# A change to a kernel

A Trainium2 kernel in raw Bass. Each change is traced through the code before it is run; then its result is given, and at the end why.

## The inputs

From the reference program:

~~~python
D_MODEL = 1024
BATCH = 1
SEQ = 512
DEPTH = 1
CHUNK = 64
D_CONV = 1024
CONV_WIDTH = 3
HEAD_DIM = 64
N_HEADS = 16
D_ATT = N_HEADS * HEAD_DIM
Q_BLOCK = 128
N_GROUPS = 4
EXPERTS_PER_GROUP = 8
N_EXPERTS = N_GROUPS * EXPERTS_PER_GROUP
TOP_K = 2
D_EXPERT = 512
MOE_BLOCK = 256
EPS = 1e-6
SPLITS = (D_CONV, D_CONV, D_CONV, D_ATT, D_ATT, D_ATT, N_HEADS, D_MODEL, D_MODEL)
D_IN_PROJ = sum(SPLITS)
DEPTH_2 = 2
RMS_EPS = 1e-6
M_HEADS = 4
M_HEAD_DIM = D_MODEL // 4
M_WIDTH = M_HEADS * M_HEAD_DIM
CONV_K = 4
P_GROUPS = 4
P_WINDOWS = (2, 4, 8, 16)
P_GROUP_DIM = D_MODEL // 4
P_WIDTH = P_GROUPS * P_GROUP_DIM
A_IN = 3 * M_WIDTH + 2 * M_HEADS + 2 * P_WIDTH
A_OUT_IN = M_WIDTH + P_WIDTH
C_HEADS = 8
QK_NOPE = 128
QK_ROPE = 64
QK_HEAD = QK_NOPE + QK_ROPE
V_HEAD = 128
Q_LORA = 384
KV_LORA = 256
C_WIDTH = C_HEADS * V_HEAD
C_IN = Q_LORA + KV_LORA + QK_ROPE + C_WIDTH
ROPE_THETA = 10000.0
N_A = (DEPTH_2 + 1) // 2
N_C = DEPTH_2 // 2
_drawn_inputs = setup_inputs
def setup_inputs(seed=0):
    out = dict(first_inputs(seed))
    for name, value in second_inputs(seed + 1).items():
        if name != "x":
            out[name + "_2"] = value
    return out
def setup_inputs(seed=0):
    import zlib
    import numpy as np
    out = dict(_drawn_inputs(seed))
    spreads = {}
    factors = {'conv_b': 3.604,
     'a_norm_g_2': 2.745,
     'a_conv_b_2': 4.515,
     'a_head_norm_g_2': 7.774,
     'a_skip_2': 8.0,
     'c_norm_g_2': 8.0,
     'c_q_norm_g_2': 8.0,
     'c_kv_norm_g_2': 8.0,
     'c_qn_g_2': 8.0,
     'c_kn_g_2': 8.0}
    for name, (base, spread) in spreads.items():
        noise = np.random.default_rng([zlib.crc32(name.encode()), seed]).standard_normal(out[name].shape)
        drawn = base * np.exp(spread * noise) if base else spread * noise
        out[name] = __import__('jax').numpy.asarray(drawn.astype(out[name].dtype))
    for name, factor in factors.items():
        out[name] = (out[name] * factor).astype(out[name].dtype)
    return out
~~~

## The kernel

This version passes the check below. Parts that the changes do not touch are left out, as marked.

~~~python
from contextlib import ExitStack
import numpy as np
import concourse.bass as bass
from concourse import mybir
F32 = mybir.dt.float32
F32R = mybir.dt.float32r
BF16 = mybir.dt.bfloat16
I32 = mybir.dt.int32
ALU = mybir.AluOpType
ACT = mybir.ActivationFunctionType
AX_X = mybir.AxisListType.X
P = 128
SEQ = 512
D = 1024
# ... lines 15 to 22 left out
FC = FE // P
# ... lines 24 to 41 left out
BASE = 16512
SLICE = 8192
RINGS = 3
BIG = 16384
# ... lines 46 to 86 left out
    n, steps, before = H1 * TT, [], ("qk", 0)
    after = {("qk", j): ("qk", j + 1) if j == 6 else ("gatt", j // 2) if j % 2 else ("v1", (j + 1) // 2) for j in range(1, 7)}
# ... lines 89 to 125 left out
def outputs_in_order():
# ... lines 127 to 137 left out
    o += [("h2T", 1, TT - 1), ("logits", 0), ("ranks", 0), ("table", 0), ("table", 1)]
# ... lines 139 to 165 left out
def banks_of(order):
    beside = {key for _, _, done, _, _, _ in head_steps() for key in done}
    used, place, turn, dense = [0] * 8, {}, 0, 0
    for key in order:
# ... lines 170 to 187 left out
        elif key[0] == "logits":
# ... lines 189 to 198 left out
def build_kernel(nc, t):
    with ExitStack() as ctx:
# ... lines 201 to 209 left out
        turned = ctx.enter_context(nc.psum_tensor("turned", [P, 1024], F32))
        bank = [turned[:, 512 * (i // 3):512 * (i // 3) + 512] if i in (0, 3)
                else ctx.enter_context(nc.psum_tensor(f"bank{i}", [P, 512], F32)) for i in range(8)]
# ... lines 213 to 282 left out
        ring_down = [big("down0", 7, shape=(P, FC, D)), big("down1", 2, shape=(P, FC, D))]
        gate_lo = [big("gate_lo0", 4, F32R), big("gate_lo1", 0, F32R)]
        up_lo = [big("up_lo0", 5, F32R), big("up_lo1", 1, F32R)]
        down_lo = [big("down_lo0", 7, F32R, (P, FC, D)), big("down_lo1", 2, F32R, (P, FC, D))]
        gate_hi = big("gate_hi", 3, F32R)
        up_hi = at("up_hi", [P, KC, FE], F32R, BASE)
        down_hi = at("down_hi", [P, FC, D], F32R, BASE + BIG)
# ... lines 290 to 471 left out
        for (name, *ix), n in ((k, n) for k, n in slice_no.items()):
# ... lines 473 to 478 left out
            if (name, *ix) in half_turn:
                last_of[n] = ("half", half_turn[(name, *ix)])
# ... lines 481 to 484 left out
        def bank_of(key):
            return bank[place_of[key][0]]
        def open_bank(pe, key):
# ... lines 488 to 490 left out
            return bank[b]
        def until_made(eng, key):
            eng.wait_ge(results, order[key] + 1)
            return bank_of(key)
# ... lines 495 to 526 left out
        gathered = sem("gathered")
        scattered = sem("scattered")
        x_turned, gate_done, up_done, down_done, sums_done = (sem(n) for n in ("x_turned", "gate_done", "up_done", "down_done", "sums_done"))
        gate_hi_made, up_hi_made, down_hi_made = sem("gate_hi_made"), sem("up_hi_made"), sem("down_hi_made")
        gate_lo_made, up_lo_made, down_lo_made = sem("gate_lo_made"), sem("up_lo_made"), sem("down_lo_made")
        x_hi_made, x_lo_made, gate_out, up_out = sem("x_hi_made"), sem("x_lo_made"), sem("gate_out"), sem("up_out")
# ... lines 533 to 552 left out
        def _(sp):
            def load_slice(n):
                src, _, _ = slices[n]
                if n >= RINGS and n not in range(slices1, slices1 + RINGS):
                    key = last_of[n - RINGS]
                    if key[0] == "half":
                        sp.wait_ge(sem("half_used"), key[1])
                    else:
                        sp.wait_ge(results, order[key] + 1)
                if isinstance(src, tuple):
                    for b, part in enumerate(src):
                        sp.dma_start(ring_view(raw, n)[:, :, b * P:(b + 1) * P], part).then_inc(w_landed[n % RINGS], 16)
                else:
                    sp.dma_start(ring_view(raw, n), src).then_inc(w_landed[n % RINGS], 16)
            def load_expert(e, p):
                sp.dma_start(ring_gate[p][:, :, :], gate_src(e)).then_inc(gate_landed[p], 16)
                sp.dma_start(ring_up[p][:, :, :], up_src(e)).then_inc(up_landed[p], 16)
                sp.dma_start(ring_down[p][:, :, :], down_src(e)).then_inc(down_landed[p], 16)
            gate_src = lambda e: t["w_e_gate"][bass.ds(e, 1)].rearrange("e (p c) n -> p (e c) n", p=P)
            up_src = lambda e: t["w_e_up"][bass.ds(e, 1)].rearrange("e (p c) n -> p (e c) n", p=P)
            down_src = lambda e: t["w_e_down"][bass.ds(e, 1)].rearrange("e (c p) n -> p (e c) n", p=P)
            def next_gate(e, p):
                sp.wait_ge(gate_done, each(e, 1, 1))
                sp.dma_start(ring_gate[p][:, :, :], gate_src(each(e, 1, 2))).then_inc(gate_landed[p], 16)
            def next_up(e, p):
                sp.wait_ge(up_done, each(e, 1, 1))
                sp.dma_start(ring_up[p][:, :, :], up_src(each(e, 1, 2))).then_inc(up_landed[p], 16)
            def next_down(e, p):
                sp.wait_ge(down_done, each(e, 1, 1))
                sp.dma_start(ring_down[p][:, :, :], down_src(each(e, 1, 2))).then_inc(down_landed[p], 16)
            for tt in range(TT):
                sp.dma_start(x_tok[:, tt, :], x_v[:, tt, :]).then_inc(x_loaded[tt], 16)
            for n in range(slices1):
                if n == slice_no[("conv_out", 0)]:
                    g0 = VECS.index("norm_ffn_g") * KC
                    sp.dma_start(gain_dram.rearrange("(c p) o -> p c o", p=P), t["vecs"][:, g0:g0 + KC].unsqueeze(2),
                                 allow_slow_non_contiguous=True).then_inc(sem("gain_row_made"), 16)
                if n == slice_no[("mix_out", 0, 0)]:
                    until_taken(sp, ("OT1", KC - 1))
                    sp.dma_start(x1_tok[:, :, :], x_v).then_inc(x_back, 16)
                    sp.wait_ge(sem("gain_row_made"), 16)
                    sp.dma_start(g_ffn[:, :], gain_dram.rearrange("d o -> o d").to_broadcast([P, D])).then_inc(sem("g_ffn_loaded"), 16)
                load_slice(n)
            sp.dma_start(w_router[:, :, :], t["w_router"]).then_inc(router_loaded, 16)
            until_taken(sp, ("att_out", KC - 1))
            load_expert(0, 0)
            sp.wait_ge(results, order[("mix_out", 1, TT - 1)] + 1)
            sp.dma_start(ring_down[1][:, :, :], down_src(1)).then_inc(down_landed[1], 16)
            for tt in range(TT):
                sp.wait_ge(sem("h2_rows"), tt + 1)
                sp.dma_start(h2_dram[tt * P:(tt + 1) * P, :], h2g[:, tt, :]).then_inc(h2_stored, 16)
# ... lines 604 to 610 stand in the diff
            next_gate((None, 0), 0)
            next_up((None, 0), 0)
            with sp.Fori(0, NE // 2 - 2) as i:
                for k in range(2):
                    e, p = (i, 1 + k), (1 + k) % 2
                    next_gate(e, p)
                    next_up(e, p)
                    next_down(expert(e, -1), 1 - p)
            next_gate((None, NE - 3), 1)
            next_up((None, NE - 3), 1)
            next_down((None, NE - 4), 0)
            sp.wait_ge(gate_done, NE - 1)
            sp.dma_start(down_last[:, :, :], down_src(NE - 1)).then_inc(sem("last_down_landed"), 16)
            sp.wait_ge(up_done, NE)
            load_slice(slices1)
            load_slice(slices1 + 1)
            sp.wait_ge(down_done, NE - 1)
            load_slice(slices1 + 2)
            count, expert_of = over_values(sp)
            with sp.If(count > 0):
                with sp.Fori(0, OVF) as i:
                    with sp.If(count > i):
                        sp.wait_ge(sem("ovf_free"), i + 1)
                        e = expert_of(i)
                        sp.dma_start(ring_gate[0][:, :, :], gate_src(e)).then_inc(sem("ovf_gate"), 16)
                        sp.dma_start(ring_up[0][:, :, :], up_src(e)).then_inc(sem("ovf_up"), 16)
                        sp.dma_start(ring_down[0][:, :, :], down_src(e)).then_inc(sem("ovf_down"), 16)
            sp.wait_ge(moe_done, 1)
            y_v = y_dram[0:TOPK * SEQ, :].rearrange("(k t p) d -> k p t d", k=TOPK, p=P)
            for tt in TILES2:
                sp.dma_start(y1_tok[:, tt, :], y_v[0, :, tt, :]).then_inc(sem(f"y1_loaded{tt}"), 16)
                sp.dma_start(y2_tok[:, tt, :], y_v[1, :, tt, :]).then_inc(sem(f"y2_loaded{tt}"), 16)
            for tt in range(TT):
                sp.wait_ge(sem("x3_made"), tt + 1)
                sp.dma_start(x3_dram[tt * P:(tt + 1) * P, :], x1_tok[:, tt, :]).then_inc(x3_stored, 16)
            first3 = slice_no[("w_out2", 0, 0)]
            for n in range(slices1 + RINGS, n_slices):
                load_slice(n)
                if n == first3:
                    until_taken(sp, ("zp", KC - 1))
                    sp.wait_ge(x3_stored, 16 * TT)
                    sp.dma_start(x4_tok[:, :, :], tok_view(x3_dram)).then_inc(sem("x3_back"), 16)
# ... lines 653 to 661 left out
        def _(pool):
# ... lines 663 to 681 left out
            pool.wait_ge(results, order[("logits", 0)] + 1)
            def gather():
                pool.indirect_dma_start(out=xg[:, :], out_offset=None, in_=h2_dram,
                                        in_offset=bass.IndirectOffsetOnAxis(ap=get_row[:, :], axis=0),
                                        bounds_check=SEQ - 1, oob_is_err=False).then_inc(gathered, 16)
# ... lines 687 to 727 left out
            pool.wait_ge(gathered, 16 * (NE // 2 + 1))
# ... lines 729 to 779 left out
        def _(act):
# ... lines 781 to 888 left out
            for i, _, done, now, pt, _ in plan:
                for key, q in now:
                    split_piece(slice_no[key], q)
                if i is not None:
# ... lines 893 to 898 left out
                    took(nc.scalar.activation(p_t[i % 4][:, 0:keys], bank_of(("S1", i))[:, 0:keys], ACT.Exp,
# ... lines 900 to 917 left out
            def attention(n_items, S, PT, O, p_buf, pT_buf, bias_made, scale, among):
                for step_ in range(n_items + LAG):
# ... lines 920 to 927 left out
                    if 0 <= i < n_items:
# ... lines 929 to 935 left out
                        took(nc.scalar.activation(p_buf[i % 4][:, 0:keys], bank_of((S, i))[:, 0:keys], ACT.Exp,
# ... lines 937 to 969 left out
            def gate_high(e, p, half):
                if half == 0:
                    act.wait_ge(gate_done, each(e, 1))
                    act.wait_ge(gate_landed[p], each((e[0], e[1] - p), 8, 16))
                cs = slice(half * KC // 2, min(half * KC // 2 + KC // 2, SPLIT_KC))
                copy(gate_hi[:, cs, :], ring_gate[p][:, cs, :]).then_inc(gate_hi_made, 1)
            def up_high(e, p):
                act.wait_ge(up_done, each(e, 1))
                act.wait_ge(up_landed[p], each((e[0], e[1] - p), 8, 16))
                for half in range(2):
                    cs = slice(half * KC // 2, min(half * KC // 2 + KC // 2, SPLIT_KC))
                    copy(up_hi[:, cs, :], ring_up[p][:, cs, :]).then_inc(up_hi_made, 1)
            def down_high(e, p):
                act.wait_ge(down_done, each(e, 1))
                act.wait_ge(down_landed[p], each((e[0], e[1] - p), 8, 16))
                for half in range(2):
                    cs = slice(half * FC // 2, (half + 1) * FC // 2)
                    copy(down_hi[:, cs, :], ring_down[p][:, cs, :]).then_inc(down_hi_made, 1)
            def x_high(e, p):
                if p == 0:
                    act.wait_ge(x_turned, e[1] // 2 + 1 if e[0] is None else e[0] + (e[1] // 2 + 1))
                copy(xs[p][:, :, 0:CAP], turned_of(p)).then_inc(x_hi_made, 1)
            def silu(e):
                act.wait_ge(sums_done, each(e, 1, 1))
                nc.scalar.activation(sg[:, :, :], bank[1][:, 0:FC * CAP].rearrange("p (f c) -> p f c", f=FC), ACT.Silu)\
                    .then_inc(silu_made, 1)
            def hx_high(e):
                act.wait_ge(gated_made, each(e, 1, 1))
                copy(hxs[:, :, 0:CAP], hx[:, :, :]).then_inc(hx_hi_made, 1)
            def gate_copy(e):
                act.wait_ge(gate_done, each(e, 1, 1))
                copy(g_sb[:, :], bank[2][:, :]).then_inc(gate_out, 1)
            def up_copy(e):
                act.wait_ge(up_done, each(e, 1, 1))
                copy(u_sb[:, :], bank[4][:, :]).then_inc(up_out, 1)
            def y_lows(e):
                act.wait_ge(down_done, each(e, 1, 1))
                copy(y_low[:, 0:512], bank[6][CAP:2 * CAP, :])
                copy(y_low[:, 512:1024], bank[7][CAP:2 * CAP, :]).then_inc(y_low_made, 1)
            def period(e, p):
                silu(expert(e, -1))
                gate_high(expert(e, 1), 1 - p, 0)
                hx_high(expert(e, -1))
                gate_copy(e)
                x_high(expert(e, 1), 1 - p)
                gate_high(expert(e, 1), 1 - p, 1)
                up_copy(e)
                up_high(expert(e, 1), 1 - p)
                y_lows(expert(e, -1))
                down_high(e, p)
            gate_high((None, 0), 0, 0)
            gate_high((None, 0), 0, 1)
            up_high((None, 0), 0)
            down_high((None, 0), 0)
            for b in range(8):
# ... lines 1025 to 1033 stand in the diff
            with act.Fori(0, NE // 2 - 1) as i:
                for k in range(2):
                    period((i, 1 + k), (1 + k) % 2)
            last = (None, NE - 1)
            silu(expert(last, -1))
            gate_copy(last)
            act.wait_ge(gate_done, NE)
            act.wait_ge(sem("last_down_landed"), 16)
            for half in range(2):
                cs = slice(half * FC // 2, (half + 1) * FC // 2)
                copy(down_hi_last[:, cs, :], down_last[:, cs, :]).then_inc(down_hi_made, 1)
                if half == 0:
                    up_copy(last)
                    hx_high(expert(last, -1))
            silu(last)
            act.wait_ge(gated_made, NE)
            copy(hxs_last[:, :, 0:CAP], hx[:, :, :]).then_inc(hx_hi_made, 1)
            y_lows(expert(last, -1))
            split(slices1, n_slices)
            act.wait_ge(down_done, NE)
            act.wait_ge(y_made, NE - 1)
            copy(y_low[:, 0:512], bank[3][CAP:2 * CAP, :])
            copy(y_low[:, 512:1024], bank[5][CAP:2 * CAP, :]).then_inc(y_low_made, 1)
            count, _ = over_values(act)
            with act.If(count > 0):
                with act.Fori(0, OVF) as i:
                    with act.If(count > i):
                        act.wait_ge(sem("ovf_gate_made"), i + 1)
                        nc.scalar.activation(sg[:, :, :], bank[2][:, 0:FC * CAP].rearrange("p (f c) -> p f c", f=FC),
                                             ACT.Silu).then_inc(sem("ovf_silu"), 1)
                        act.wait_ge(sem("ovf_y_made"), i + 1)
                        copy(ys[0][:, 0:512], bank[6][0:CAP, :])
                        copy(ys[0][:, 512:1024], bank[7][0:CAP, :]).then_inc(sem("ovf_ys"), 1)
            step(nc.scalar.activation(mark[:, 3:4], const[:, C_ONE:C_ONE + 1], ACT.Sqrt))
            act.wait_ge(moe_done, 1)
            made = 0
            for tt in TILES2:
                made += 1
                act.wait_ge(sem("x2_made"), made)
                if tt == TILE_ON_PE:
                    squares(x2_psum[:, :], junk2[:, :], tt)
                else:
                    squares(x1_tok[:, tt, :], junk2[:, :], tt)
# ... lines 1077 to 1316 left out
        def _(pe):
# ... lines 1318 to 1348 left out
            def token_wide(name, n, cols, terms, ready=None, before={}, after=None, tile_ready=None, between={}):
                banks = [bank_of((name, n, tt)) for tt in range(TT)]
# ... lines 1351 to 1389 left out
            def idle_turns(out, n):
                for _ in range(n):
                    pe.transpose(out[:, 0:P], ident, ident)
# ... lines 1393 to 1421 left out
            idle_turns(bank[7], 27)
# ... lines 1423 to 1433 left out
            def dense_group(key, g):
                wh, wl = weights(slice_no[slice_of(key)]) if g == 0 else (ring_view(r, slice_no[slice_of(key)]) for r in (w_hi, w_lo))
                out = open_bank(pe, key) if g == 0 else bank_of(key)
# ... lines 1437 to 1489 left out
            def logits_of(tt):
                for h in range(2):
                    until_taken(pe, ("h2T", h, tt))
                out = open_bank(pe, ("logits", 0)) if tt == 0 else bank_of(("logits", 0))
                for c in range(KC):
                    ins = pe.matmul(out[:, tt * 36:(tt + 1) * 36], h2T[:, tt, c, :], w_router[:, c, :], start=c == 0, stop=c == KC - 1)
                return ins
            def after_mix(tt):
                if tt >= 1:
                    turn_x1(1, tt - 1)
                if tt == 2:
                    pe.wait_ge(sem("router_scaled"), 1)
                if tt >= 2:
                    logits_of(tt - 2)
            def turn_first():
                for tt in range(TT):
                    turn_x1(0, tt)
            mix_terms = [(mixT_hi, mixT_lo, 0), (mixT_hi, mixT_lo, 4)]
            token_wide("mix_out", 0, 512, mix_terms, chunk_taken("att_out"))
            token_wide("mix_out", 1, 512, mix_terms, before={1: turn_first}, after=after_mix)
            turn_x1(1, TT - 1)
            logits_of(TT - 2)
            logits_of(TT - 1).then_inc(results, 1)
            pe.wait_ge(sem("hots_made"), 1)
            out = open_bank(pe, ("ranks", 0))
            for tt in range(TT):
                for b in range(tt + 1):
                    pe.matmul(out[:, tt * NE:(tt + 1) * NE], up_b[:, :] if b == tt else ones_b[:, :],
                              hots[:, b, :, :].rearrange("p g e -> p (g e)"), start=b == 0, stop=b == tt)
            for b in range(TT):
                ins = pe.matmul(out[:, TT * NE:(TT + 1) * NE], ones_b[:, :], hots[:, b, :, :].rearrange("p g e -> p (g e)"),
                                start=b == 0, stop=b == TT - 1)
            ins.then_inc(results, 1)
            pe.wait_ge(sem("slots_made"), 1)
            out = open_bank(pe, ("table", 0))
            for q in range(TOPK * TT):
                ins = pe.matmul(out[0:CAP, 0:NE], hot_slot[:, q, :], hot_block[:, q, 0:NE], start=q == 0, stop=q == TOPK * TT - 1)
            ins.then_inc(results, 1)
            until_taken(pe, ("logits", 0))
            idle_turns(bank_of(("logits", 0)), 26)
            pe.wait_ge(sem("slots_made"), 2)
            out = open_bank(pe, ("table", 1))
# ... lines 1532 to 1537 stand in the diff
                rows = xg[:, :].rearrange("t (p c) -> t c p", c=KC)
                return pe.transpose(turned[:, c * P:(c + 1) * P], rows[:, c, :], ident)
            def turn_rows(done):
                rows = xg[0:CAP, :].rearrange("t (p c) -> t c p", c=KC)
                for c in range(KC):
                    ins = pe.transpose(bank[0][:, c * CAP:(c + 1) * CAP], rows[:, c, :], ident[0:CAP, 0:CAP])
                ins.then_inc(done, 1)
            def up_product(out, w, x, done):
                for f in range(FC):
                    for c in range(KC):
                        ins = pe.matmul(out[:, f * CAP:(f + 1) * CAP], w[:, c, f * P:(f + 1) * P], x[:, c, :],
                                        start=c == 0, stop=c == KC - 1)
                ins.then_inc(done, 1)
            def down_product(w, x, done):
                for a in range(2):
                    for f in range(FC):
                        ins = pe.matmul(bank[6 + a][0:CAP, :], x[:, f, :], w[:, f, a * 512:(a + 1) * 512],
                                        start=f == 0, stop=f == FC - 1)
                ins.then_inc(done, 1)
            def row_product(out, x, wh, wl, w, c, e, low_made):
                if c % (KC // 2) == 0:
                    pe.wait_ge(low_made, each(e, 2, 1 + c // (KC // 2)))
                if c >= SPLIT_KC:
                    return pe.matmul(out[:, :], x[:, c, :].bitcast(F32), w[:, c, :], start=False, stop=c == KC - 1)
                pe.matmul(out[:, :], x[:, c, :], wh[:, c, :], start=c == 0, stop=False)
                return pe.matmul(out[:, :], x[:, c, :], wl[:, c, :], start=False, stop=c == KC - 1)
            def both_halves(out, x, wh, wl, w, e, low_made, done):
                for c in range(KC):
                    ins = row_product(out, x, wh, wl, w, c, e, low_made)
                ins.then_inc(done, 1)
            def gate_waits(e, p):
                pe.wait_ge(gate_out, each(e, 1))
                pe.wait_ge(x_lo_made, each(e, 1, 1))
            def gate_product(e, p):
                gate_waits(e, p)
                both_halves(bank[2], xs[p], gate_hi, gate_lo[p], ring_gate[p], e, gate_lo_made, gate_done)
            def sum_waits(e):
                pe.wait_ge(gate_out, each(e, 1, 1))
                pe.wait_ge(up_out, each(e, 1, 1))
                pe.wait_ge(gated_made, each(e, 1))
            def sum_of(k):
                src, f = (g_sb, u_sb)[k // FC], k % FC
                return pe.matmul(bank[1][:, k * CAP:(k + 1) * CAP], src[:, f * P:(f + 1) * P], twice[:, :], start=True, stop=True)
# ... lines 1581 to 1585 left out
            def turn_waits(e):
                pe.wait_ge(x_lo_made, each(e, 1))
                pe.sem_inc(turn, 1)
                pe.wait_ge(gathered, each(e, 8, 16))
                pe.sem_inc(turn, 1)
            def gate_among(e, p, turn_next):
                gate_waits(e, p)
                for c in range(KC):
                    ins = row_product(bank[2], xs[p], gate_hi, gate_lo[p], ring_gate[p], c, e, gate_lo_made)
                    if c == KC - 1:
                        ins.then_inc(gate_done, 1)
                    if c == 1:
                        sum_waits(expert(e, -1))
                        if turn_next:
                            turn_waits(expert(e, 1))
                    if c % 2 == 1:
                        for k in (c - 1, c):
                            ins = sum_of(k)
                            if k == KC - 1:
                                ins.then_inc(sums_done, 1)
                        if turn_next:
                            for k in (c - 1, c):
                                ins = turn_pair(k)
                                if k == KC - 1:
                                    ins.then_inc(x_turned, 1)
            def down_both(e, p):
                pe.wait_ge(hx_lo_made, each(e, 1, 1))
                pe.wait_ge(y_made, each(e, 1))
                for f in range(FC):
                    if f % (FC // 2) == 0:
                        pe.wait_ge(down_lo_made, each(e, 2, 1 + f // (FC // 2)))
                    for w in (down_hi, down_lo[p]):
                        for a in range(2):
                            ins = pe.matmul(bank[6 + a][:, :], hxs[:, f, :], w[:, f, a * 512:(a + 1) * 512],
                                            start=f == 0 and w is down_hi, stop=f == FC - 1 and w is not down_hi)
                ins.then_inc(down_done, 1)
            def up_both(e, p):
                both_halves(bank[4], xs[p], up_hi, up_lo[p], ring_up[p], e, up_lo_made, up_done)
            def period(e, p):
                gate_among(e, p, turn_next=p == 1)
                up_both(e, p)
                down_both(expert(e, -1), 1 - p)
            pe.wait_ge(sem("routed"), 1)
            pe.wait_ge(gathered, 16)
# ... lines 1630 to 1635 stand in the diff
                for k in range(2):
                    period((i, 1 + k), (1 + k) % 2)
            last = (None, NE - 1)
            gate_among(last, 1, turn_next=False)
            up_both(last, 1)
            sums(last)
            down_both(expert(last, -1), 0)
            pe.wait_ge(hx_lo_made, NE)
            for f in range(FC):
                if f % (FC // 2) == 0:
                    pe.wait_ge(down_lo_made, 2 * (NE - 1) + 1 + f // (FC // 2))
                for w in (down_hi_last, down_lo_last):
                    for a in range(2):
                        ins = pe.matmul(bank[(3, 5)[a]][:, :], hxs_last[:, f, :], w[:, f, a * 512:(a + 1) * 512],
                                        start=f == 0 and w is down_hi_last, stop=f == FC - 1 and w is not down_hi_last)
            ins.then_inc(down_done, 1)
            count, _ = over_values(pe)
            with pe.If(count > 0):
                with pe.Fori(0, OVF) as i:
                    with pe.If(count > i):
                        pe.wait_ge(sem("ovf_x"), i * 16 + 16)
                        pe.sem_inc(turn, 1)
                        turn_rows(sem("ovf_turned"))
                        pe.wait_ge(sem("ovf_xt"), i + 1)
                        pe.wait_ge(sem("ovf_gate"), i * 16 + 16)
                        up_product(bank[2], ring_gate[0], xT, sem("ovf_gate_made"))
                        pe.wait_ge(sem("ovf_up"), i * 16 + 16)
                        up_product(bank[4], ring_up[0], xT, sem("ovf_up_made"))
                        pe.wait_ge(sem("ovf_hx"), i + 1)
                        pe.wait_ge(sem("ovf_down"), i * 16 + 16)
                        down_product(ring_down[0], hx, sem("ovf_y_made"))
            pe.wait_ge(moe_done, 1)
            idle_turns(bank[6], 22)
            for a in range(2):
                pe.matmul(bank[3 * a][:, :], ident, x1_tok[:, TILE_ON_PE, a * 512:(a + 1) * 512], start=True, stop=False)
            pe.wait_ge(sem("w_diag_made"), TOPK)
            pe.wait_ge(sem(f"y1_loaded{TILE_ON_PE}"), 16)
            for a in range(2):
                pe.matmul(bank[3 * a][:, :], w_diag[:, 0, :], y1_tok[:, TILE_ON_PE, a * 512:(a + 1) * 512], start=False, stop=False)
            pe.wait_ge(sem(f"y2_loaded{TILE_ON_PE}"), 16)
            for a in range(2):
                ins = pe.matmul(bank[3 * a][:, :], w_diag[:, 1, :], y2_tok[:, TILE_ON_PE, a * 512:(a + 1) * 512], start=False, stop=True)
            ins.then_inc(sem("x2_summed"), 1)
            pe.wait_ge(sem("x2_made"), 2 * TT - 2)
            idle_turns(bank[6], 24)
# ... lines 1681 to 1841 left out
        def _(dve):
# ... lines 1843 to 2087 left out
            src = until_made(dve, ("logits", 0))
            took(V.tensor_tensor(lg[:, :, :], src[:, 0:TT * 36].rearrange("p (t n) -> p t n", t=TT),
                                 rstd[:, 0:TT].unsqueeze(2).to_broadcast([P, TT, 36]), ALU.mult), ("logits", 0))
            until_taken(dve, ("logits", 0))
# ... lines 2092 to 2101 left out
                step(V.tensor_reduce(low, cand_, AX_X, ALU.min))
                step(V.tensor_tensor(one, over_t(back[:, 0:n], n), on_row(low, n), ALU.is_equal))
            g_top, low, g_val, top1, top2, dif, e2, den = (sm[:, k, 0:4] for k in range(8))
            step(V.tensor_reduce(g_top, lg_g, AX_X, ALU.max))
            first_of(lg_g, g_top, NG, cand_g[:, :, :], one_g[:, :, :], low)
            V.tensor_tensor(cand_g[:, :, :], lg_g, on_row(g_top, NG), ALU.subtract).then_inc(sem("router_e1"), 1)
            step(V.tensor_tensor(wide[:, :, :, :], lg_e, one_g[:, :, :].unsqueeze(3).to_broadcast([P, TT, NG, EPG]), ALU.mult))
            step(V.tensor_reduce(les[:, :, :], wide[:, :, :, :].rearrange("p t g e -> p t e g"), AX_X, ALU.add))
            step(V.tensor_reduce(top1, les[:, :, :], AX_X, ALU.max))
            first_of(les[:, :, :], top1, EPG, cand[:, :, :], one1[:, :, :], low)
            step(V.scalar_tensor_tensor(out=les2[:, :, :], in0=one1[:, :, :], scalar=MASKED, in1=les[:, :, :],
                                        op0=ALU.mult, op1=ALU.add))
            step(V.tensor_reduce(top2, les2[:, :, :], AX_X, ALU.max))
            first_of(les2[:, :, :], top2, EPG, cand[:, :, :], one2[:, :, :], low)
            for k, one in enumerate((one1, one2)):
                ins = V.tensor_tensor(hot[:, k, :, :, :], one[:, :, :].unsqueeze(2).to_broadcast([P, TT, NG, EPG]),
                                      one_g[:, :, :].unsqueeze(3).to_broadcast([P, TT, NG, EPG]), ALU.mult)
            step(ins)
            V.tensor_tensor(hots[:, :, :, :], hot[:, 0, :, :, :], hot[:, 1, :, :, :], ALU.add).then_inc(sem("hots_made"), 1)
            V.tensor_tensor(dif, top2, top1, ALU.subtract).then_inc(sem("router_e3"), 1)
            dve.wait_ge(sem("router_e2"), 1)
            step(V.memset(ones_e[:, :], 1.0))
            step(V.tensor_reduce(g_val, eg[:, :, :], AX_X, ALU.add))
            step(V.reciprocal(g_val, g_val))
            src = until_made(dve, ("ranks", 0))
            of_expert = hot[:, :, :, :, :].rearrange("p k t g e -> p k t (g e)")
            wide2 = hot_slot[:, :, 0:NE].rearrange("p (k t) e -> p k t e", k=TOPK)
            V.tensor_scalar(counts[:, 8:], src[:, TT * NE:(TT + 1) * NE], -1.0, None, ALU.add)
            step(V.tensor_tensor(wide2, of_expert, src[:, 0:TT * NE].rearrange("p (t e) -> p t e", t=TT).unsqueeze(1)
                                 .to_broadcast([P, TOPK, TT, NE]), ALU.mult))
            step(V.tensor_reduce(counts[:, 0:8], hot_slot[:, :, 0:NE], AX_X, ALU.add))
            step(V.tensor_scalar(blocks[:, :], counts[:, :], 1.0 / CAP, 0.5 / CAP - 0.5, ALU.mult, ALU.add))
            step(V.tensor_scalar(blocks[:, :], blocks[:, :], ROUNDER, None, ALU.add))
            took(V.tensor_scalar(blocks[:, :], blocks[:, :], -ROUNDER, None, ALU.add), ("ranks", 0))
            until_taken(dve, ("ranks", 0))
            def low_half(lo, raw_, hi, e, half, hi_made_, lo_made_):
                n = hi.shape[1] // 2
                cs = slice(half * n, min(half * n + n, SPLIT_KC))
                dve.wait_ge(hi_made_, each(e, 2, 1 + half))
                V.tensor_tensor(lo[:, cs, :], raw_[:, cs, :], hi[:, cs, :].bitcast(F32), ALU.subtract).then_inc(lo_made_, 1)
            def gate_low_half(e, p, half):
                low_half(gate_lo[p], ring_gate[p], gate_hi, e, half, gate_hi_made, gate_lo_made)
# ... lines 2144 to 2149 stand in the diff
            def down_low(e, p):
                for half in range(2):
                    low_half(down_lo[p], ring_down[p], down_hi, e, half, down_hi_made, down_lo_made)
            def x_low(e, p):
                dve.wait_ge(x_hi_made, each(e, 1, 1))
                V.tensor_tensor(xs[p][:, :, CAP:], turned_of(p),
                                xs[p][:, :, 0:CAP].bitcast(F32), ALU.subtract).then_inc(x_lo_made, 1)
            def gated(e):
                dve.wait_ge(silu_made, each(e, 1, 1))
                V.tensor_tensor(hx[:, :, :], sg[:, :, :], bank[1][:, FC * CAP:].rearrange("p (f c) -> p f c", f=FC), ALU.mult)\
                    .then_inc(gated_made, 1)
            def hx_low(e):
                dve.wait_ge(hx_hi_made, each(e, 1, 1))
                V.tensor_tensor(hxs[:, :, CAP:], hx[:, :, :], hxs[:, :, 0:CAP].bitcast(F32), ALU.subtract).then_inc(hx_lo_made, 1)
            def y_sum(e, p):
                dve.wait_ge(y_low_made, each(e, 1, 1))
                dve.wait_ge(scattered, each(e, 16, 16))
                for a in range(2):
                    ins = V.tensor_tensor(ys[p][:, a * 512:(a + 1) * 512], bank[6 + a][0:CAP, :], y_low[:, a * 512:(a + 1) * 512], ALU.add)
                ins.then_inc(y_made, 1)
            def period(e, p):
                gated(expert(e, -1))
                hx_low(expert(e, -1))
                gate_low_half(expert(e, 1), 1 - p, 0)
                x_low(expert(e, 1), 1 - p)
                gate_low_half(expert(e, 1), 1 - p, 1)
                up_low(expert(e, 1), 1 - p)
                y_sum(expert(e, -1), 1 - p)
                down_low(e, p)
            start, slot, low_row, high_row = (sm[:, k, :] for k in range(10, 14))
            row = const[:, C_ROW:C_SPARE]
            V.scalar_tensor_tensor(out=slot, in0=blocks[:, 0:8], scalar=-float(CAP), in1=counts[:, 0:8], op0=ALU.mult, op1=ALU.add)
            step(V.scalar_tensor_tensor(out=low_row, in0=blocks[:, 0:8], scalar=0.5, in1=row, op0=ALU.is_lt, op1=ALU.mult))
            V.tensor_tensor(hot_slot[:, :, :], over_q(iota, CAP), on_q(slot, CAP), ALU.is_equal)
            V.tensor_tensor(hot_block[:, :, 0:NE], of_expert.rearrange("p k t e -> p (k t) e"), on_q(low_row, NE), ALU.mult)\
                .then_inc(sem("slots_made"), 1)
            step(V.tensor_scalar(novf[:, :], blocks[:, 8:], 0.0, None, ALU.max))
            step(V.tensor_tensor_scan(incl[:, :], ones_e[:, :], novf[:, :], 0.0, ALU.mult, ALU.add))
            step(V.tensor_tensor(first[:, :], incl[:, :], novf[:, :], ALU.subtract))
            V.tensor_tensor(twice[:, :], ident[:, 0:CAP], ident[:, CAP:2 * CAP], ALU.add)
            src = until_made(dve, ("table", 0))
            step(V.tensor_scalar(slot_p[:, :], src[0:CAP, 0:2], -1.0, 0.0, ALU.add, ALU.max))
            step(V.tensor_scalar(slot_q[:, :], slot_p[:, :], float(SEQ), -float(SEQ), ALU.is_ge, ALU.mult))
            for x in range(2):
                V.tensor_tensor(get_row[half_rows(x), :], slot_q[:, x:x + 1], slot_p[:, x:x + 1], ALU.add).then_inc(sem("get_ready"), 1)
            took(V.tensor_scalar(slot_r[:, 0:NE], src[0:CAP, 0:NE], -1.0, None, ALU.add), ("table", 0))
            V.memset(mark[:, 6:7], 0.0).then_inc(sem("routed"), 1)
            gate_low_half((None, 0), 0, 0)
            step(V.tensor_tensor(starts_e[:, :, :].rearrange("p (k t) e -> p k t e", k=TOPK), of_expert,
                                 first[:, :].unsqueeze(1).unsqueeze(1).to_broadcast([P, TOPK, TT, NE]), ALU.mult))
            V.tensor_reduce(start, starts_e[:, :, :], AX_X, ALU.add)
            step(V.tensor_tensor(high_row, row, low_row, ALU.subtract))
            step(V.tensor_tensor(start, start, blocks[:, 0:8], ALU.add))
            step(V.tensor_tensor(hot_block[:, :, NE:], over_q(iota[:, 1:17], 16), on_q(start, 16), ALU.is_equal))
            V.tensor_tensor(hot_block[:, :, NE:], hot_block[:, :, NE:], on_q(high_row, 16), ALU.mult).then_inc(sem("slots_made"), 1)
            gate_low_half((None, 0), 0, 1)
            src = until_made(dve, ("table", 1))
            took(V.tensor_scalar(slot_r[:, NE:], src[0:CAP, 0:NBLK - NE], -1.0, None, ALU.add), ("table", 1))
            until_taken(dve, ("table", 1))
            step(V.tensor_scalar(slot_u[:, :], slot_r[:, :], 0.0, None, ALU.is_lt))
            step(V.scalar_tensor_tensor(out=slot_u[:, :], in0=slot_u[:, :], scalar=const[0:CAP, C_SPARE:C_SPARE + 1], in1=slot_r[:, :],
                                        op0=ALU.mult, op1=ALU.add))
            step(V.tensor_scalar(slot_g[:, :], slot_u[:, :], float(SEQ), None, ALU.is_ge))
            step(V.scalar_tensor_tensor(out=slot_g[:, :], in0=slot_g[:, :], scalar=-float(SEQ), in1=slot_u[:, :], op0=ALU.mult, op1=ALU.add))
            V.tensor_copy(table[:, :, 1], slot_u[:, :])
            V.tensor_copy(table[:, :, 0], slot_g[:, :]).then_inc(sem("table_made"), 1)
            dve.wait_ge(sem("router_e4"), 1)
            step(V.tensor_scalar(den, e2, 1.0, None, ALU.add))
            step(V.reciprocal(den, den))
            step(V.tensor_tensor(tok_w[:, 0, :], den, g_val, ALU.mult))
            step(V.tensor_tensor(tok_w[:, 1, :], tok_w[:, 0, :], e2, ALU.mult))
            x_low((None, 0), 0)
            step(V.tensor_tensor(ovt[:, :, :], incl[:, :].unsqueeze(1).to_broadcast([P, 16, NE]),
                                 iota[:, 0:16].unsqueeze(2).to_broadcast([P, 16, NE]), ALU.is_le))
            step(V.tensor_reduce(ovs[:, 0:16], ovt[:, :, :], AX_X, ALU.add))
            step(V.tensor_scalar(ovs[:, 0:16], ovs[:, 0:16], float(NE - 1), None, ALU.min))
# ... lines 2226 to 2234 stand in the diff
                    period((i, 1 + k), (1 + k) % 2)
            last = (None, NE - 1)
            gated(expert(last, -1))
            hx_low(expert(last, -1))
            low_half(down_lo_last, down_last, down_hi_last, last, 0, down_hi_made, down_lo_made)
            dve.wait_ge(hx_lo_made, NE - 1)
            gated(last)
            dve.wait_ge(hx_hi_made, NE)
            V.tensor_tensor(hxs_last[:, :, CAP:], hx[:, :, :], hxs_last[:, :, 0:CAP].bitcast(F32), ALU.subtract).then_inc(hx_lo_made, 1)
            low_half(down_lo_last, down_last, down_hi_last, last, 1, down_hi_made, down_lo_made)
            y_sum(expert(last, -1), 0)
            dve.wait_ge(y_low_made, NE)
            dve.wait_ge(scattered, 16 * NE)
            for a in range(2):
                ins = V.tensor_tensor(ys[1][:, a * 512:(a + 1) * 512], bank[(3, 5)[a]][0:CAP, :], y_low[:, a * 512:(a + 1) * 512], ALU.add)
            ins.then_inc(y_made, 1)
            count, _ = over_values(dve)
            with dve.If(count > 0):
                with dve.Fori(0, OVF) as i:
                    with dve.If(count > i):
                        dve.wait_ge(sem("ovf_turned"), i + 1)
                        V.tensor_copy(xT[:, :, :], bank[0][:, :].rearrange("p (c n) -> p c n", c=KC)).then_inc(sem("ovf_xt"), 1)
                        dve.wait_ge(sem("ovf_silu"), i + 1)
                        dve.wait_ge(sem("ovf_up_made"), i + 1)
                        V.tensor_tensor(hx[:, :, :], sg[:, :, :], bank[4][:, 0:FC * CAP].rearrange("p (f c) -> p f c", f=FC), ALU.mult)\
                            .then_inc(sem("ovf_hx"), 1)
            for q in range(TOPK):
                V.tensor_scalar(w_diag[:, q, :], ident, tok_w[:, q, TILE_ON_PE:TILE_ON_PE + 1], None, ALU.mult)\
                    .then_inc(sem("w_diag_made"), 1)
            dve.wait_ge(moe_done, 1)
            split(slices1, n_slices)
            made = 0
            for tt in TILES2:
                if tt == TILE_ON_PE:
                    dve.wait_ge(sem("x2_summed"), 1)
                    made += 1
                    V.tensor_tensor(x2g_tok[:, tt, :], x2_psum[:, :], gfin[:, :], ALU.mult).then_inc(sem("x2_made"), 1)
                    continue
                dve.wait_ge(sem(f"y1_loaded{tt}"), 16)
                step(V.scalar_tensor_tensor(out=x1_tok[:, tt, :], in0=y1_tok[:, tt, :], scalar=tok_w[:, 0, tt:tt + 1],
                                            in1=x1_tok[:, tt, :], op0=ALU.mult, op1=ALU.add))
                dve.wait_ge(sem(f"y2_loaded{tt}"), 16)
                made += 1
# ... lines 2278 to 2515 left out
            def rope_tables(k):
                for n, (c, half) in enumerate(((0, 0), (1, 1), (0, 1), (1, 0))):
                    ins = V.tensor_tensor(qtab[:, n, :, :], cs_t[:, c, :, :], bc(gr[:, k, half * HALF:(half + 1) * HALF]), ALU.mult)
# ... lines 2519 to 2655 left out
~~~

## The check

Each version is built for the chip and then run in the instruction-level simulator with its race detector on. The run must end, and the outputs must be finite and agree with the reference within bounds. A version can fail by a data race, a semaphore race, a deadlock, NaN or inf, wrong values, a read of memory that it has not written, or a refusal by the build. The simulator fills memory that was never written with NaN and refuses most reads of bytes that still belong to an earlier tile.

## Change 1, to the kernel above

~~~diff
--- before.py
+++ after.py
@@ -604,7 +604,6 @@
             sp.wait_ge(results, order[("logits", 0)] + 1)
             sp.dma_start(ring_up[1][:, :, :], up_src(1)).then_inc(up_landed[1], 16)
             sp.wait_ge(h2_stored, 16 * TT)
-            sp.wait_ge(gathered, 16)
             sp.dma_start(ring_gate[1][:, :, :], gate_src(1)).then_inc(gate_landed[1], 16)
             sp.wait_ge(sem("over_made"), 1)
             sp.dma_start(gfin[:, :], t["norm_final_g"].unsqueeze(0).to_broadcast([P, D])).then_inc(gfin_loaded, 16)
@@ -1025,9 +1024,10 @@
                 act.wait_ge(drained[b], moe_drained(b))
             act.wait_ge(sem("routed"), 1)
             x_high((None, 0), 0)
+            act.wait_ge(x_lo_made, 1)
+            x_high((None, 1), 1)
+            gate_high((None, 1), 1, 0)
             gate_copy((None, 0))
-            gate_high((None, 1), 1, 0)
-            x_high((None, 1), 1)
             gate_high((None, 1), 1, 1)
             up_copy((None, 0))
             up_high((None, 1), 1)
@@ -1532,6 +1532,7 @@
             for q in range(TOPK * TT):
                 ins = pe.matmul(out[0:CAP, 0:NBLK - NE], hot_slot[:, q, :], hot_block[:, q, NE:], start=q == 0, stop=q == TOPK * TT - 1)
             ins.then_inc(results, 1)
+            idle_turns(bank_of(("logits", 0)), 16)
             for b in range(8):
                 pe.wait_ge(drained[b], moe_drained(b))
             def turn_pair(c):
@@ -1630,6 +1631,7 @@
             for c in range(KC):
                 ins = turn_pair(c)
             ins.then_inc(x_turned, 1)
+            idle_turns(bank[6], 12)
             gate_product((None, 0), 0)
             up_both((None, 0), 0)
             with pe.Fori(0, NE // 2 - 1) as i:
@@ -2144,6 +2146,8 @@
             def gate_low(e, p):
                 for half in range(2):
                     gate_low_half(e, p, half)
+            def down_low_half(e, p, half):
+                low_half(down_lo[p], ring_down[p], down_hi, e, half, down_hi_made, down_lo_made)
             def up_low(e, p):
                 for half in range(2):
                     low_half(up_lo[p], ring_up[p], up_hi, e, half, up_hi_made, up_lo_made)
@@ -2226,9 +2230,10 @@
             step(V.tensor_copy(ovs[:, 16:17], incl[:, NE - 1:NE]))
             V.tensor_copy(over[:, 0:17], ovs[:, 0:17]).then_inc(sem("over_made"), 1)
             up_low((None, 0), 0)
-            down_low((None, 0), 0)
+            down_low_half((None, 0), 0, 0)
             x_low((None, 1), 1)
             gate_low((None, 1), 1)
+            down_low_half((None, 0), 0, 1)
             up_low((None, 1), 1)
             with dve.Fori(0, NE // 2 - 1) as i:
                 for k in range(2):
~~~

### Trace

1. The hunks in order.
 - SP drops `sp.wait_ge(gathered, 16)` ahead of the load into `ring_gate[1]`.
 - ACT adds `act.wait_ge(x_lo_made, 1)` and moves `x_high((None, 1), 1)` and `gate_high((None, 1), 1, 0)` ahead of `gate_copy((None, 0))`. This touches `xs[1]`, `turned` (banks 0 and 3), `gate_hi` and bank 2.
 - PE adds 16 idle transposes into the logits bank after table 1, and 12 into bank 6 after `x_turned`.
 - DVE defines `down_low_half` and moves half 1 of expert 0 behind `x_low` and `gate_low` of expert 1.

2. SP: can the load into `ring_gate[1]` now overtake a user of its bytes? `gate_lo1` is `big` 0, so gate ring 1 appears to be that slot. Its own load line is left out. Still ahead of it are `sp.wait_ge(results, order[("logits", 0)] + 1)` and `sp.wait_ge(h2_stored, 16 * TT)`. The second covers all four DMAs reading `h2g`, each worth a full 16, and the Trainium skill's DMA page makes the full count the completion signal. The gather reads `h2_dram` and writes `xg`, neither named as ring memory. Whether router scratch shares slot 0 cannot be read from the printed lines; no printed line shows such an overlap.

3. Does a later SP line lose an order it took from `gathered`? The `gfin` load waits for `over_made`, which DVE raises after `x_low((None, 0), 0)`. That needs `x_hi_made` 1, hence `x_turned` 1, which PE raises after its own `pe.wait_ge(gathered, 16)`. The chain restores the order. `next_gate((None, 0), 0)` waits for `gate_done` 1, later still.

4. ACT: can the new wait hang? `x_high((None, 0), 0)` waits for `x_turned` 1 and raises `x_hi_made` to 1. DVE then reaches `x_low((None, 0), 0)` and raises `x_lo_made` to 1. Before that DVE needs table 1, `router_e4` and earlier work. The old ACT order needed the same, since `gate_copy((None, 0))` waits for `gate_done` 1 and PE's `gate_waits` needs `x_lo_made` 1. No new dependence arises.

5. Is `turned` complete for `x_high` with p = 1, which has no `x_turned` wait? The eight `turn_pair(c)` transposes take all 128 rows of `xg`, both experts, into 1024 columns before the one increment. ACT waited for that increment with p = 0. The data is there.

6. Do ACT and DVE meet in banks 0 and 3? The Trainium skill's PSUM page makes even two reads of one bank and quadrant a collision. DVE's `x_low` for expert 0 is finished at `x_lo_made` 1, which ACT now awaits. DVE's `x_low((None, 1), 1)` waits for `x_hi_made` 2, raised when ACT's copy completes. Meanwhile PE writes banks 6, 2 and 4. The next turning into `turned` waits for `x_lo_made` of the pair in `turn_waits`. That closes it.

7. `gate_high((None, 1), 1, 0)` waits for `gate_done` 1 and `gate_landed[1]` 16. The first proves PE finished with expert 0's `gate_hi`, and PE had waited for DVE's `gate_lo_made` 2, so DVE's reads are over too. The landing waits on nothing ACT does after this point. `gate_copy` then reads bank 2; PE's rewrite in `gate_among` for expert 1 waits for `gate_out` 1. Gate halves still increment 3, then 4.

8. DVE order: down half 0 (`down_hi_made` 1), `x_low` 1, `gate_low` 1 (`gate_hi_made` 3, 4), down half 1 (`down_hi_made` 2), `up_low` 1. ACT made both `down_hi` halves early. Its next overwrite, `down_high` for expert 1, waits for `down_done` 1, and PE gets there only past `down_lo_made` 2. PE uses gate 1, up 1, then down 0, so the late half blocks nothing cyclically. In the first Fori trip the counts are as before, 2 per expert; the middle and last trips are unchanged.

9. Idle turns into bank 6: PE has waited for `drained[b]` on all eight banks. The first reader of bank 6 follows `down_done` 1, and `down_both` starts afresh with `start=f == 0`. PE writes land in issue order. `ident` is an existing operand for the same call.

10. Idle turns into the logits bank: DVE's read of it ended by `until_taken(pe, ("logits", 0))`. Could that bank also hold table 1, which DVE may be reading in the meantime? The placement in `banks_of` is left out. Table 0 evidently lives elsewhere, because the older 26 turns run while DVE may read it. Table 1 is a later key with its own `open_bank`; nothing printed puts it on the logits bank, though nothing excludes it.

11. Could `xs[1]`, now written before `gate_done` 1, overlay live scratch? Table 1's matmuls precede `x_turned` in PE order, so their operands are finished. Other tenants are not printed.

12. No certain fault was found. The riskiest new access is ACT's earlier read of `turned` for expert 1, closed by `act.wait_ge(x_lo_made, 1)`. The remaining doubt is the unseen placement of table 1 and slot 0, which would show as a data race. The forecast is a pass.

Verdict before the run: it passes the check (chance of passing: 77 in 100).

### Result

The version passed the check. It also gave the right result on a Trainium2 chip.

## Why change 1 passed

A near version failed with a data race:

~~~text
PsumBankConflict: PSUM bank conflict (core 0): DVE READ(turned) and the earlier Activation READ(turned) both use PSUM bank 0, partitions 0-31, and nothing orders them: the earlier instruction is Activation instruction #338 and engine DVE is only synchronized with Activation instructions through #337.
Prior Instruction I-1791 : ACT Activation out=[dt.float32r@xs1_163_set:[[1024, 128], [128, 8], [1, 64]]] in=[dt.float32@turned_set+64:[[1024, 128], [128, 8], [1, 64]], 0, 1, 0] func=ActivationFunctionType.Copy  update:S[x_hi_made]++1
[cut]
~~~

From that version to this one:

~~~diff
--- before.py
+++ after.py
@@ -1025,4 +1025,5 @@
             act.wait_ge(sem("routed"), 1)
             x_high((None, 0), 0)
+            act.wait_ge(x_lo_made, 1)
             x_high((None, 1), 1)
             gate_high((None, 1), 1, 0)
~~~

The easiest break was two engines reading `turned` together. `x_high((None, 1), 1)` now follows `x_high((None, 0), 0)` with only the added wait between them, and DVE's `x_low((None, 0), 0)` reads the same tensor once `x_hi_made` reaches 1. The PSUM skill page supplies the rule: two different engines must not access one bank in the same 32-partition quadrant at once, two reads included and at disjoint columns too.

The near version lacked `act.wait_ge(x_lo_made, 1)`. Its message shows that: Activation #338, writing `xs1_163_set` from `turned_set+64` and updating `x_hi_made`, is `x_high((None, 1), 1)`. DVE was ordered only through #337, likely `x_high((None, 0), 0)`. The DVE read is likely `x_low((None, 0), 0)`, since the message does not name its instruction; `x_low((None, 1), 1)` waits for `x_hi_made` 2.

The added wait stops ACT until DVE's `x_low` has raised `x_lo_made` to 1. In the kernel before the change, `gate_copy((None, 0))` came first; its `gate_done` 1 needs PE's `gate_waits`, which needs `x_lo_made` 1, so the order followed from there. The new wait adds no cycle: DVE's increment needs only `x_hi_made` 1, which the first copy supplies, and work already ahead of it.

The trace in hindsight. Step 6 decided it: it named the read-against-read collision in banks 0 and 3 and the line that closes it, which is the near version's difference. One remark in step 2 is false: the load line of `ring_gate[1]` is printed in the diff, and what is left out is the line that allocates the ring. The step's conclusion does not change. The pass speaks against the doubts of steps 2, 10 and 11: the simulator reported no overlap with ring slot 0, no clash of the 16 idle turns with table 1 and no earlier tenant of `xs[1]` still live. Those three rested on left-out lines (the allocation of the gate rings, parts of `banks_of`, other tenants), and step 2's slot for `ring_gate[1]` was inferred from `gate_lo1`.

To carry over. When a copy out of PSUM is moved ahead of a wait that ordered it only indirectly, check that another engine's read of the same bank and quadrant is still ordered against it, disjoint columns included.
